# A change to a kernel

A Trainium2 kernel in raw Bass. Each change is traced through the code before it is run; then its result is given, and at the end why.

## The inputs

From the reference program:

~~~python
D_MODEL = 1024
BATCH = 1
SEQ = 512
DEPTH = 2
GRID_W = 64
CTX_LEN = 256
HEAD_DIM = 64
N_HEADS_A = 8
N_KV_A = 2
N_HEADS_B = 8
N_HEADS_C = 8
N_KV_C = 2
MIX_WIDTH = HEAD_DIM * (N_HEADS_A + N_HEADS_B + N_HEADS_C)
Q_BLOCK = 128
NB_ROWS = 8
NB_COLS = 16
WINDOW = 128
ROPE_THETA = 10000.0
EPS = 1e-6
IN_SIZES = (
    N_HEADS_A * HEAD_DIM, N_KV_A * HEAD_DIM, N_KV_A * HEAD_DIM,
    N_HEADS_B * HEAD_DIM, N_HEADS_B * HEAD_DIM, N_HEADS_B * HEAD_DIM,
    N_HEADS_C * HEAD_DIM, N_KV_C * HEAD_DIM, N_KV_C * HEAD_DIM,
    MIX_WIDTH,
)
IN_WIDTH = sum(IN_SIZES)
N_EVEN = (DEPTH + 1) // 2
N_ODD = DEPTH // 2
RNN_WIDTH = D_MODEL // 2
LRU_HEADS = 8
LRU_HEAD_DIM = RNN_WIDTH // LRU_HEADS
LRU_CONV = 4
LRU_C = 8.0
LRU_A_MIN = 0.9
LRU_A_MAX = 0.999
HYENA_WIDTH = D_MODEL // 2
HYENA_ORDER = 2
HYENA_SHORT_CONV = 3
FILTER_EMB = 33
FILTER_HIDDEN = 64
HYENA_DECAY_TARGET = 1e-2
HYENA_FAST_PCT = 0.3
HYENA_SLOW_PCT = 1.5
HYENA_SHIFT = 0.05
CONF_KERNEL = 31
N_MOD = 6
def setup_inputs(seed=0):
    out = dict(first_inputs(seed))
    for name, value in second_inputs(seed + 1).items():
        if name != "x":
            out[name + "_2"] = value
    return out
def setup_inputs(seed=0):
    import zlib
    import numpy as np
    out = dict(_drawn_inputs(seed))
    spreads = {}
    factors = {'q_norm_a': 8.0,
     'k_norm_a': 8.0,
     'rpb_b': 8.0,
     'sink_c': 8.0,
     'conv_a_b_2': 3.457,
     'lru_br_2': 64.0,
     'lru_bi_2': 38.52,
     'conv_b_b_2': 7.634,
     'cf_b1_2': 8.0,
     'cf_dw_b_2': 8.0,
     'cf_ln_g_2': 2.8,
     'cf_ln_b_2': 33.04,
     'cf_b2_2': 24.26,
     'norm2_g_2': 2.72}
    for name, (base, spread) in spreads.items():
        noise = np.random.default_rng([zlib.crc32(name.encode()), seed]).standard_normal(out[name].shape)
        drawn = base * np.exp(spread * noise) if base else spread * noise
        out[name] = __import__('jax').numpy.asarray(drawn.astype(out[name].dtype))
    for name, factor in factors.items():
        out[name] = (out[name] * factor).astype(out[name].dtype)
    return out
~~~

## The kernel

This version passes the check below. Parts that the changes do not touch are left out, as marked.

~~~python
import numpy as np
import concourse.bass as bass
from concourse import mybir
from contextlib import ExitStack
P = 128
D = 1024
KT = D // P
N = 512
NC = 256
NA = N + NC
TT = N // P
DEPTH = 2
HD = 64
# ... lines 14 to 18 left out
RING = 4
RING_MORE = 2
UNIT = 2048
# ... lines 22 to 89 left out
PRODUCTS = [(1, "X"), (2, "Z"), (6, "X"), (5, "Y"), (7, "X"), (3, "Y"), (4, "X")]
# ... lines 91 to 96 left out
BLOCK_PRODUCTS = [1, 2, 6, 5, 7, 3, 4]
BLOCK_K = KT // 2
BLOCK_N = NA // 2
# ... lines 100 to 121 left out
def block_slots(i, tiles):
# ... lines 123 to 125 left out
    total, done, least, before = sum(weight(x) for x in todo[early:]), 0, 0, 0
    out = [(-1, item) for item in todo[:early]]
    for item in todo[early:]:
# ... lines 129 to 134 left out
        before = at
    return out
def inserted(layer, i):
# ... lines 138 to 145 left out
    if kind == "B":
        out = through("k", 2) + through("q", parts) + through("v", 2)
        gates = through("g", parts)
# ... lines 149 to 157 left out
    gates = through("g", parts)
# ... lines 159 to 194 left out
def schedule(layer):
    tiles = 6 if layer == 0 else TT
    steps = [(i, t) for i in range(len(PAIRS)) for t in range(tiles)]
    last = len(steps) - 1
    slots = {n: [] for n in range(-1, last + 1)}
    for i in range(1, len(PAIRS)):
# ... lines 201 to 205 left out
        total, done, least, before = sum(weight(x) for x in todo), 0, 0, None
        for item in todo:
# ... lines 208 to 212 left out
            before = at
# ... lines 214 to 264 left out
SQUARES_BEFORE = {"attention": [KT, 2 * KT], "even": 4 * KT}
class Count:
    def __init__(self):
        self.big = self.pt = self.units = self.steps = 0
# ... lines 269 to 273 left out
    def next(self, name, k=1):
        self.seen[name] = self.seen.get(name, 0) + k
        return self.value(self.seen[name], self.per.get(name, 0))
    def next_big(self):
        self.big += 1
        return self.big - 1
# ... lines 280 to 292 left out
    def fills(self, k):
        return self.value(k + 1, self.per.get("big", 0))
    def over(self, k):
        return self.value(k // 2 + 1, self.per.get("big", 0) // 2)
# ... lines 297 to 314 left out
def build(nc, A):
# ... lines 316 to 322 left out
    MOE_ALL = MOE_UNITS * MOE_PAIRS
    MOE_RING = 16
    MOE_TURN = 2 * MOE_UNITS
    moe_base = [len(first_units), len(first_units) + MOE_ALL + len(second_units)]
    ring_base = [len(first_units), len(first_units) + len(second_units)]
    assert len(second_units) % RING == 0 and MOE_TURN % MOE_RING == 0 and MOE_ALL % MOE_RING == 0
    with ExitStack() as ctx:
# ... lines 330 to 333 left out
        W = sb("W", [P, RING + RING_MORE, UNIT])
# ... lines 335 to 337 left out
        HT = sb("HT", [P, KT, NA])
# ... lines 339 to 343 left out
        EPSC = sb("EPSC", [P, 2])
# ... lines 345 to 351 left out
        BIG = [pb(f"BIG{s}", [P, 1024]) for s in range(2)]
        PT = pb("PT", [P, 1024])
# ... lines 354 to 358 left out
        def vec(name, a, n=1):
            return VEC[:, VOFF[name] + a:VOFF[name] + a + n]
# ... lines 361 to 439 left out
        WIN = W[:, hyena_slots[0], :].rearrange("p (a b) -> p a b", b=N)
        DFT_IN, DFT_OUT = (W[:, hyena_slots[x], :].rearrange("p (a k b) -> p a k b", a=4, k=2) for x in (1, 2))
        SPECTRUM = [x.rearrange("p g s (w n) -> p g w s n", w=2) for x in (KR, KS)]
        OUT_BANKS = [PT[:, 0:N], PT[:, N:2 * N], PJ[0][:, 0:N], PJ[1][:, 0:N]]
        HTF = HT[:, :, :].rearrange("p a b -> p (a b)")
        FS, FD, UT = (HTF[:, x * 2048:(x + 1) * 2048].rearrange("p (a b) -> p a b", b=N) for x in range(3))
        at = Arena()
        CU = at(KT, N)
        CY = at(KT, N)
        CSIG = at(2, N)
        CFT = at(2, N)
# ... lines 451 to 466 left out
        ROW2, ROW3 = (HXT.rearrange("p a b -> p (a b)")[:, x * N:x * N + N] for x in range(2))
        LOGT = ROW2
        assert at.at <= conformer_end
        at.at = conformer_end
        MORE = 6
        W_MORE = at(MORE, UNIT)
# ... lines 473 to 478 stand in the diff
                slot = W[:, (moe_base[0] + m) % RING, :]
            elif m < RING + RING_MORE:
                slot = W[:, m, :]
            elif m < RS_SLOT:
                slot = W_MORE[:, m - RING - RING_MORE, :]
            elif m == RS_SLOT:
# ... lines 485 to 488 left out
        def sem(name):
            return ctx.enter_context(nc.semaphore(name))
# ... lines 491 to 493 left out
        unit_loaded = [sem(f"unit_loaded{s}") for s in range(RING)]
        moe_loaded = [sem(f"moe_loaded{s}") for s in range(MOE_RING)]
        unit_used = sem("unit_used")
        big_filled = sem("big_filled")
        big_free = [sem("big_free0"), sem("big_free1")]
# ... lines 499 to 507 left out
        h_ready = sem("h_ready")
# ... lines 509 to 559 left out
        filt_ready = sem("filt_ready")
        spec_ready = sem("spec_ready")
        filt_summed = sem("filt_summed")
        y_half_filled = sem("y_half_filled")
        ht_read = sem("ht_read")
        y_half_copied = sem("y_half_copied")
        partial_done = sem("partial_done")
# ... lines 567 to 572 stand in the diff
        ln_scaled = sem("ln_scaled")
        cf_add = sem("cf_add")
        router_loaded = sem("router_loaded")
        block_done = sem("block_done")
        probs_ready = sem("probs_ready")
        slots_ready = sem("slots_ready")
        logits_exp = sem("logits_exp")
# ... lines 580 to 583 left out
        BLOCK_TOKENS = XC[:, :, :].rearrange("p a b -> p (a b)")\
            .rearrange("p (x k n) -> p x k n", x=4, n=BLOCK_N)
        ADDED = ARENA_AND_RS[:, ROPE_AT + N:ROPE_AT + N + 3 * BLOCK_K * P]\
            .rearrange("p (x k n) -> p x k n", x=3, n=P)
        def block_uses():
            units, me = [], Count()
            for y, item in enumerate(schedule(0)[1]):
                what = item[0]
                if what == "mm" and item[4] == 0:
                    me.next_pj()
                elif what == "block":
# ... lines 595 to 598 left out
                    if item[4] == BLOCK_K - 1:
# ... lines 600 to 701 left out
        def _(sp):
# ... lines 703 to 705 left out
            def load(n, src):
                if n >= RING:
                    sp.wait_ge(unit_used, n - RING + 1)
                sp.dma_start(W[:, n % RING, :], src).then_inc(unit_loaded[n % RING], 16)
            def experts(layer):
# ... lines 711 to 726 left out
                for m in range(RING):
                    sp.wait_ge(unit_used, base + m - RING + 1)
# ... lines 729 to 751 left out
            for u in range(len(second_units)):
                n = ring_base[0] + u
                before = moe_base[0] + MOE_ALL - (MOE_RING - u if u < RING else RING - u)
                sp.wait_ge(unit_used, before + 1)
                sp.dma_start(W[:, n % RING, :], A["units2"][u]).then_inc(unit_loaded[n % RING], 16)
            experts(1)
            for k in range(KT):
                sp.wait_ge(out_ready, k + 1)
                sp.dma_start(A["out"][:, k, :], HT[:, k, 0:N]).then_inc(out_stored, 16)
            sp.wait_ge(out_stored, 16 * KT)
        @block.gpsimd
        def _(pool):
# ... lines 764 to 787 left out
            def add_weights(u):
                n, (a11, a12, a21, a22) = weights_of(u)
                pool.wait_ge(unit_loaded[n % RING], 16 * (n // RING + 1))
# ... lines 791 to 794 left out
                pool.tensor_tensor(ADDED[:, 0], a21, a22, ALU.add).then_inc(weights_added, 1)
                pool.wait_ge(weights_added, 4 * u + 1)
                pool.tensor_tensor(ADDED[:, 1], ADDED[:, 0], a11, ALU.add).then_inc(weights_added, 1)
                pool.tensor_tensor(a21, a21, a11, ALU.add).then_inc(weights_added, 1)
                pool.wait_ge(weights_added, 4 * u + 2)
                pool.tensor_tensor(ADDED[:, 2], ADDED[:, 1], a12, ALU.add).then_inc(weights_added, 1)
# ... lines 801 to 821 left out
                    load_mod_rows(x)
                else:
                    load_mod_vectors(1)
            pool.wait_ge(h_scaled, 4 * KT)
            pool.dma_start(XC[:, :, N:NA], A["ctx2"]).then_inc(ctx2_loaded, 16)
            pool.wait_ge(mod_made, len(MOD_OPS))
            pool.dma_start(W[:, RING, :], A["lru"]).then_inc(lru_w_loaded, 16)
# ... lines 829 to 834 stand in the diff
            unit = {"n": 0, "open": 0}
            def mm(out, lhsT, rhs, start, stop, skip=False):
                ins = pe.matmul(out, lhsT, rhs, start=start, stop=stop, skip_group_check=skip)
                if unit["open"]:
                    assert not (start and stop)
                    ins.then_inc(unit_used, unit["open"])
                    unit["open"] = 0
                return ins
            def next_unit():
                n = unit["n"]
                unit["n"] += 1
                pe.wait_ge(unit_loaded[n % RING], 16 * (n // RING + 1))
                return W[:, n % RING, :]
            def unit_done():
                unit["open"] += 1
            def mod_rows():
# ... lines 851 to 853 left out
                for x in range(MOD_UNITS):
                    w = next_unit().rearrange("p (k n) -> p k n", k=KT)
                    for half in range(2):
                        for j in range(4):
                            c = 4 * (4 * half + j)
                            last = mm(BIG[k_use % 2][32 * j:32 * j + 32, x * 256:x * 256 + 256],
                                      CCS[:, c:c + 32], w[:, 4 * half + j, :], half == 0, half == 1)
                    unit_done()
# ... lines 862 to 876 left out
            def project(w, cols, src, n, K_TILES=KT, follow=False, last_output=None):
# ... lines 878 to 881 left out
                for k in range(K_TILES):
                    lhsT = w[:, k, cols]
                    if follow:
                        pe.wait_ge(h_ready, me.next("h_ready"))
# ... lines 886 to 889 left out
                if n > N:
                    for k in range(K_TILES):
                        if follow:
                            pe.wait_ge(h_ready, me.next("h_ready"))
# ... lines 894 to 946 left out
            def attention(layer):
# ... lines 948 to 967 left out
                for item in order:
                    what, x = item[0], item[1]
                    if what == "mm":
# ... lines 971 to 982 left out
                        if which == "k" and i == 0:
                            pe.wait_ge(h_ready, me.next("h_ready"))
# ... lines 985 to 992 left out
                    elif what == "block":
                        _, i, which, position, k = item
# ... lines 995 to 1001 left out
                        product = BLOCK_PRODUCTS[position]
                        if k == 0:
                            use = next_pj()
                            if product in (6, 7, 3):
                                pe.wait_ge(weights_added, 4 * block_unit + {6: 2, 7: 3, 3: 4}[product])
                            if block_unit == 0 and product in (6, 7, 4):
                                pe.wait_ge(token_blocks, {6: 2, 7: 3, 4: 4}[product])
                        lower = BLOCK_K + k
# ... lines 1010 to 1152 left out
                for pair, position in PRODUCT_ORDER:
# ... lines 1154 to 1157 left out
                    banks = product_banks(me, pair)
                    product, name = PRODUCTS[position]
# ... lines 1160 to 1192 left out
                    last.then_inc(early_filled if (pair, position) in EARLY else products_filled, 1)
# ... lines 1194 to 1214 left out
            def even_layer():
# ... lines 1216 to 1312 left out
                def rest(w, m, out, conv_uses=None):
                    for k in range(4, KT):
                        if conv_uses:
                            pe.wait_ge(big_free[conv_uses[k - 4] % 2], me.over(conv_uses[k - 4]))
                        last = mm(out, w[:, k, m % 2 * P:m % 2 * P + P], HY[:, k - 4, :], False, k == KT - 1)
# ... lines 1318 to 1325 left out
                unit_done()
# ... lines 1327 to 1329 left out
                unit_done()
# ... lines 1331 to 1334 left out
                unit_done()
# ... lines 1336 to 1339 left out
                for m in range(4):
                    rest(w[m // 2], m, OUT_BANKS[m], conv_uses if m == 0 else None).then_inc(partial_done, 1)
                    if m % 2:
                        unit_done()
                rest(w[2], 4, BIG[k_use % 2][:, 0:N]).then_inc(big_filled, 1)
                for m in range(5, KT):
                    if m == 6:
                        unit_done()
                        w.append(out_units())
                    k_use = me.next_big()
                    pe.wait_ge(big_free[k_use % 2], me.over(k_use - 2))
# ... lines 1351 to 1372 stand in the diff
                last.then_inc(big_filled, 1)
                keep_clock(3)
                norm_sums(N)
                keep_clock(4)
                for u in range(4):
                    w = next_unit().rearrange("p (k n) -> p k n", k=KT)
                    for half in range(2):
                        project(w, slice(half * P, half * P + P), CU, N, follow=u == 0 and half == 0)
                    unit_done()
            def experts(layer):
# ... lines 1383 to 1386 left out
                for k in range(KT):
                    pe.wait_ge(h_ready, me.next("h_ready"))
                    c, e = k % 4 * 32, (layer * KT + k) * N_EXPERTS
                    last = mm(PT[c:c + 32, 0:N], ROUTER[:, e:e + 32], HT[:, k, 0:N], k < 4, k >= 4)
                last.then_inc(pt_filled, 1)
                def token_rows(t):
# ... lines 1393 to 1395 left out
                    for k in range(KT):
                        last = pe.transpose(BIG[k_use % 2][:, k * P:k * P + P], HT[:, k, t * P:t * P + P],
# ... lines 1398 to 1403 left out
                for t in range(TT):
                    last = pe.matmul(PT[:, N + t * 16:N + t * 16 + 16], LOGT[:, t * P:t * P + P], const("sel16"),
# ... lines 1406 to 1442 left out
                halves = []
# ... lines 1444 to 1452 left out
                pe.wait_ge(big_free[halves[0][0]], halves[0][1])
                def expert_pair(done, last_pair):
# ... lines 1455 to 1476 left out
                    def both_experts(out, rows, which):
                        for q in range(4):
                            if which == 0 and q == 2:
                                pe.wait_ge(big_free[halves[1][0]], halves[1][1])
# ... lines 1481 to 1582 left out
        def _(act):
# ... lines 1584 to 1601 left out
            def root_of_mean(n, summed=False):
# ... lines 1603 to 1608 left out
                act.activation(RS[:, 0:n], BIG[k_use % 2][:, 0:n], ACT.Ln, bias=EPSC[:, 0:1],
                               scale=1.0 / (D if summed else 32 * D))\
# ... lines 1611 to 1618 left out
            def attention(layer):
# ... lines 1620 to 1624 left out
                for item in order:
                    what, x = item[0], item[1]
                    if what == "mm":
# ... lines 1628 to 1639 left out
                        if which == "g":
                            act.activation(GATE_T[:, a:b], src, ACT.Tanh, scale=0.5).then_inc(gate_tanh, 1)
                            continue
                        dst = {"k": K[:, kv % 2, :], "q": Q[:, i % 2, :], "v": SQT}[which]
                        scale = HD ** -0.5 if which == "q" and kind != "A" else 1.0
# ... lines 1645 to 1647 left out
                        act.activation(out, src, ACT.Copy, scale=scale).then_inc(pj_free[use[0]], 1)
# ... lines 1649 to 1653 left out
                    elif what == "block":
                        _, i, which, position, k = item
# ... lines 1656 to 1659 left out
                        product = BLOCK_PRODUCTS[position]
# ... lines 1661 to 1677 left out
                        scale = -1.0 if tile else block_scale(i, which)
# ... lines 1679 to 1686 left out
                    elif what == "tanh":
# ... lines 1688 to 1690 left out
                        act.activation(GATE_T, SG[:, x % 2, :], ACT.Tanh, scale=0.5).then_inc(gate_tanh, 1)
# ... lines 1692 to 1698 left out
                    elif what == "v_tokens":
                        for a, b in ((0, 4), (4, 7 if PAIRS[x][0] == "B" else 6)):
# ... lines 1701 to 1703 left out
                            act.activation(V[:, kv % 2, a:b, :].rearrange("p a b -> p (a b)"),
                                           PT[:, bank:bank + (b - a) * P], ACT.Copy).then_inc(t_copied, 1)
                    elif what.startswith("norm_"):
                        n = NA if what == "norm_k" else nq
                        scale, bias = (1.0 / HD, 0) if what == "norm_k" else (1.0, 1)
                        for a, b in ((0, N), (N, n)):
                            if b > a:
                                norm_use = me.next_pj()
                                act.wait_ge(pj_filled, norm_use[2])
                                act.activation(SQT[:, a:b], PJ[norm_use[0]][:, 0:b - a], ACT.Ln,
                                               bias=EPSC[:, bias:bias + 1], scale=scale)\
                                    .then_inc(pj_free[norm_use[0]], 1)
                        act.wait_ge(pj_free[norm_use[0]], norm_use[1] + 1)
                        act.activation(SQT[:, 0:n], SQT[:, 0:n], ACT.Exp, scale=-0.5).then_inc(qk_rs, 1)
# ... lines 1718 to 1734 left out
                    elif what in ("T", "T2"):
# ... lines 1736 to 1738 left out
                        for a in spans:
# ... lines 1740 to 1743 left out
                            act.activation(PTS[:, a:a + w], PT[:, bank:bank + w], ACT.Copy).then_inc(t_copied, 1)
# ... lines 1745 to 1751 left out
            def mod_rows(step):
                k_use = me.next_big()
                act.wait_ge(big_filled, me.fills(k_use))
                act.activation(MODR[:, step, :], BIG[k_use % 2][:, :], ACT.Copy).then_inc(big_free[k_use % 2], 1)
# ... lines 1756 to 1760 left out
            def even_layer():
                act.wait_ge(pads_ready, me.next("pads_ready"))
                act.activation(SPT[:, 0, :], vec("lru_lam", 0, 8), ACT.Abs).then_inc(act_chain, 1)
                act.wait_ge(act_chain, me.next("act_chain"))
                act.activation(SPT[:, 1, :], SPT[:, 0, :], ACT.Exp, scale=-1.0).then_inc(lam_exp, 1)
                act.preload_act_table(ACT.Gelu_apprx_tanh)
                for t in range(4):
                    k_use = me.next_big()
                    act.wait_ge(big_filled, me.fills(k_use))
# ... lines 1770 to 1772 left out
                for t in range(4):
                    k_use = me.next_big()
                    act.wait_ge(big_filled, me.fills(k_use))
# ... lines 1776 to 1778 left out
                def lru_gates_and_decay(t):
# ... lines 1780 to 1783 left out
                    for d in range(2):
                        for g, (dst, name) in enumerate(((LR, "lru_br"), (IX, "lru_bi"))):
# ... lines 1786 to 1791 left out
                            act.wait_ge(big_filled, me.fills(k_use))
                            act.activation(dst[:, d, :], BIG[k_use % 2][:, 0:NA], ACT.Sigmoid,
                                           bias=vec(name, d * 4 + t)).then_inc(big_free[k_use % 2], 1)
# ... lines 1795 to 1809 left out
                for t in range(12):
# ... lines 1811 to 1815 left out
                    act.wait_ge(big_filled, me.fills(k_use))
# ... lines 1817 to 1828 left out
                def first_halves():
                    for _ in range(4):
                        k_use = me.next_big()
                        act.wait_ge(big_filled, me.fills(k_use))
                        act.activation(TA[:, k_use % 2, :], BIG[k_use % 2][:, 0:N], ACT.Copy).then_inc(half_copied, 1)
                def signal_tokens():
                    for half in range(2):
                        k_use = me.next_big()
                        act.wait_ge(big_filled, me.fills(k_use))
                        act.activation(UT[:, 2 * half:2 * half + 2, :],
                                       BIG[k_use % 2][:, :].rearrange("p (a b) -> p a b", b=N), ACT.Copy)\
                            .then_inc(big_free[k_use % 2], 1)
                def raw_spectrum():
                    for x in range(4):
# ... lines 1843 to 1845 left out
                        act.wait_ge(big_filled, me.fills(k_use))
                        act.activation(raw, BIG[k_use % 2][:, :].rearrange("p (a n) -> p a n", n=256), ACT.Copy)\
# ... lines 1848 to 1854 left out
                me.big += 4
                signal_tokens()
                first_halves()
                me.big += 4
                uses = [None] * 4 + list(range(me.big, me.big + 4))
                me.big += 4
                return uses
# ... lines 1862 to 1872 stand in the diff
                mean_use = me.big
                me.big += 1
                for k in range(KT):
                    if k < KT - 1:
                        act.wait_ge(centred, me.next("centred"))
                    else:
                        act.wait_ge(big_free[mean_use % 2], me.over(mean_use))
                    act.activation(HT[:, k, 0:N], CY[:, k, :], ACT.Square).then_inc(squares, 1)
                k_use = me.next_big()
                act.wait_ge(big_filled, me.fills(k_use))
                act.activation(RS[:, 0:N], BIG[k_use % 2][:, 0:N], ACT.Copy).then_inc(big_free[k_use % 2], 1)
                k_use = me.next_big()
                act.wait_ge(big_filled, me.fills(k_use))
                act.activation(RS[:, 0:N], BIG[k_use % 2][:, 0:N], ACT.Ln, bias=EPSC[:, 0:1], scale=1.0 / (32 * D))\
                    .then_inc(big_free[k_use % 2], 1)
                act.wait_ge(big_free[k_use % 2], me.over(k_use))
                act.activation(RS[:, 0:N], RS[:, 0:N], ACT.Exp, scale=-0.5).then_inc(rs_ready, 1)
                act.preload_act_table(ACT.Silu)
                for k in range(KT):
                    act.wait_ge(ln_scaled, me.next("ln_scaled"))
                    act.activation(CU[:, k, :], CY[:, k, :], ACT.Silu, bias=vec("cf_ln_b", k)).then_inc(h_ready, 1)
                uses = list(range(me.big, me.big + KT))
                for k in range(KT):
# ... lines 1896 to 1898 left out
                    act.wait_ge(big_filled, me.fills(k_use))
                    act.activation(CFT[:, k % 2, :], BIG[k_use % 2][:, 0:N], ACT.Identity,
                                   bias=vec("cf_b2", k)).then_inc(cf_add, 1)
                return uses
            def experts(layer):
                for t in range(TT):
                    k_use = me.next_big()
                    act.wait_ge(big_filled, me.fills(k_use))
                    act.activation(HTOK[:, t, :], BIG[k_use % 2][:, :], ACT.Copy).then_inc(big_free[k_use % 2], 1)
# ... lines 1908 to 1912 left out
                def gathered():
                    k_use = me.next_big()
                    act.wait_ge(big_filled, me.fills(k_use))
                    act.activation(XS.rearrange("p a b -> p (a b)"), BIG[k_use % 2][:, :], ACT.Copy)\
                        .then_inc(big_free[k_use % 2], 1)
                for half in range(2):
                    k_use = me.next_big()
                    act.wait_ge(big_filled, me.fills(k_use))
                    act.activation(XS[:, 4 * half:4 * half + 4, :].rearrange("p a b -> p (a b)"),
                                   BIG[k_use % 2][:, 0:512], ACT.Copy).then_inc(big_free[k_use % 2], 1)
                def expert_pair(last_pair):
                    me.pt += 1
                    k_use = me.next_big()
                    act.wait_ge(big_filled, me.fills(k_use))
# ... lines 1927 to 1930 left out
                    act.activation(HXT.rearrange("p a b -> p (a b)"), PT[:, :], ACT.Copy).then_inc(pt_free, 1)
# ... lines 1932 to 1935 left out
                    act.activation(YK[:, 0:512], BIG[k_use % 2][:, 0:512], ACT.Copy).then_inc(y_half_copied, 1)
                    act.wait_ge(big_filled, me.fills(k_use))
                    act.activation(YK[:, 512:1024], BIG[k_use % 2][:, 512:1024], ACT.Copy).then_inc(big_free[k_use % 2], 1)
# ... lines 1939 to 1946 left out
            act.activation(CCS[:, 0:32], vec("cvec", 0, 32), ACT.Silu).then_inc(cvec_ready, 1)
# ... lines 1948 to 1950 left out
            for k in range(KT):
                act.activation(HT[:, k, :], XC[:, k, :], ACT.Square).then_inc(squares, 1)
# ... lines 1953 to 1971 left out
        def _(dve):
# ... lines 1973 to 1992 left out
            def add_squares(n, m, before):
                if m >= 2:
                    dve.wait_ge(squares, before + m)
# ... lines 1996 to 2013 left out
            def add_gated(n, gates, before, tiles=range(KT)):
                for m in tiles:
                    k_use = me.next_big()
                    dve.wait_ge(big_filled, me.fills(k_use))
# ... lines 2018 to 2023 left out
            def block_tokens():
                dve.wait_ge(h_ready, 2 * KT)
                b11, b12 = HT[:, 0:BLOCK_K, 0:BLOCK_N], HT[:, 0:BLOCK_K, BLOCK_N:NA]
                b21, b22 = HT[:, BLOCK_K:KT, 0:BLOCK_N], HT[:, BLOCK_K:KT, BLOCK_N:NA]
                t1, t2, t3, t4 = (BLOCK_TOKENS[:, x] for x in range(4))
                dve.tensor_tensor(t1, b11, b12, ALU.subtract).then_inc(token_blocks, 1)
                dve.wait_ge(token_blocks, 1)
                dve.scalar_tensor_tensor(t2, b22, -1.0, t1, ALU.mult, ALU.subtract).then_inc(token_blocks, 1)
                dve.tensor_tensor(t3, b22, b12, ALU.subtract).then_inc(token_blocks, 1)
                dve.wait_ge(token_blocks, 2)
                dve.scalar_tensor_tensor(t4, t2, -1.0, b21, ALU.mult, ALU.subtract).then_inc(token_blocks, 1)
            def attention(layer):
# ... lines 2036 to 2041 left out
                for item in order:
# ... lines 2043 to 2060 left out
                    elif what == "block":
                        _, i, which, position, k = item
                        if which == "kv" and (position, k) == (0, 0):
                            kv += 1
                        if k == 0:
                            before, use = use, me.next_pj()
                        product = BLOCK_PRODUCTS[position]
# ... lines 2068 to 2071 left out
                        if product in (2, 7):
                            dve.wait_ge(pj_free[before[0]], before[1] + 1)
                        dve.wait_ge(pj_filled, use[2])
                        scale = -1.0 if tile else block_scale(i, which)
# ... lines 2076 to 2152 left out
            def outputs_from_products(layer, nq):
                n = nq // 2
                before = SQUARES_BEFORE["attention"][layer]
# ... lines 2156 to 2180 left out
                t1, t2, t3, t4 = (token_sum(x, n) for x in range(4))
# ... lines 2182 to 2199 left out
            def maximum(layer, i, h, t, c):
# ... lines 2201 to 2224 left out
                dve.tensor_reduce(STAT[:, c:c + 1], out[:, a:b], AX.X, ALU.max, negate=True).then_inc(max_ready, 1)
# ... lines 2226 to 2232 left out
            def even_layer():
                for t in range(4):
                    k_use = me.next_big()
                    dve.wait_ge(big_filled, me.fills(k_use))
# ... lines 2237 to 2239 left out
                    convolve(CXC[:, t, :], CXR[:, t, :], NC, 4, lambda j: vec("conv_a_w", j * 4 + t),
                             vec("conv_a_b", t)).then_inc(xa_ready, 1)
# ... lines 2242 to 2303 left out
                for t in range(12):
# ... lines 2305 to 2311 left out
                    convolve(HY[:, t, :], HYR[:, t % 2, :], N, 3, lambda j: vec("conv_b_w", j * 12 + t),
                             vec("conv_b_b", t)).then_inc(hy_ready, 1)
# ... lines 2314 to 2317 left out
                dve.wait_ge(unit_loaded[window_at % RING], 16 * (window_at // RING + 1))
# ... lines 2319 to 2321 left out
                def filters():
                    for t in range(TT):
                        k_use = me.next_big()
                        dve.wait_ge(big_filled, me.fills(k_use))
# ... lines 2326 to 2352 left out
                def fold_raw(first_use):
                    for x in range(4):
# ... lines 2355 to 2357 left out
                        dve.wait_ge(big_free[(first_use + x) % 2], me.over(first_use + x))
# ... lines 2359 to 2361 left out
                def signal_spectrum():
# ... lines 2363 to 2366 left out
                    for g in range(2):
                        for half in range(2):
# ... lines 2369 to 2381 left out
                            dve.tensor_tensor(out[:, 1, :], zr[:, 0, :], zr[:, 1, :], ALU.subtract)
                            dve.tensor_tensor(out[:, 2, :], ur[:, 0, :], ur[:, 1, :], ALU.subtract)
                            dve.tensor_tensor(out[:, 3, :], ur[:, 0, :], ur[:, 1, :], ALU.add).then_inc(spec_ready, 1)
                            dve.wait_ge(spec_ready, me.next("spec_ready"))
                def back_to_tokens(o):
                    for c in range(4):
                        k_use = me.next_big()
                        dve.wait_ge(big_filled, me.fills(k_use))
                        u = HY[:, c, :].rearrange("p (m r) -> p r m", r=2)
                        link(dve.scalar_tensor_tensor(u, u, vec("filt_bias", o * 4 + c),
# ... lines 2392 to 2400 left out
                first_use = me.big
                me.big += 4
                back_to_tokens(0)
                fold_raw(first_use)
                me.big += 2
                signal_spectrum()
                back_to_tokens(1)
                for m in range(4):
                    dve.wait_ge(partial_done, m + 1)
                    dve.scalar_tensor_tensor(XC[:, m, 0:N], OUT_BANKS[m], mod(2, 2, m, 0), XC[:, m, 0:N],
# ... lines 2411 to 2423 stand in the diff
                        lo, hi = max(0, -s) * GRID_W, (ROWS - max(0, s)) * GRID_W
                        ins = dve.scalar_tensor_tensor(CY[:, j, lo:hi], CU[:, j, lo + s * GRID_W:hi + s * GRID_W],
                                                       vec("cf_dw_w", (s + TAPS) * KT + j), CY[:, j, lo:hi],
                                                       ALU.mult, ALU.add)
                        if s == shifts[-1]:
                            ins.then_inc(dw_ready, 1)
# ... lines 2430 to 2433 left out
                dve.wait_ge(big_filled, me.fills(k_use))
# ... lines 2435 to 2441 left out
                for k in range(KT):
                    dve.scalar_tensor_tensor(CY[:, k, :], CY[:, k, :], vec("cf_ln_g", k), RS[:, 0:N],
                                             ALU.mult, ALU.mult).then_inc(ln_scaled, 1)
                for m in range(KT):
# ... lines 2446 to 2448 left out
                    dve.scalar_tensor_tensor(XC[:, m, 0:N], CFT[:, m % 2, :], mod(3, 2, m, 0), XC[:, m, 0:N],
                                             ALU.mult, ALU.add).then_inc(big_free[k_use % 2], 1)
            def experts(layer):
# ... lines 2452 to 2455 left out
                dve.tensor_copy(LOGT, PT[:, 0:N]).then_inc(pt_free, 1)
# ... lines 2457 to 2461 left out
                dve.tensor_tensor(PROBS, logits, top.unsqueeze(2).to_broadcast([P, TT, N_EXPERTS]),
                                  ALU.subtract).then_inc(pt_free, 1)
# ... lines 2464 to 2498 left out
                def expert_pair(these, following):
# ... lines 2500 to 2503 left out
                    dve.tensor_copy(GSCAT, PT[:, 0:N]).then_inc(pt_free, 1)
# ... lines 2505 to 2508 left out
                    dve.wait_ge(big_filled, me.fills(k_use))
# ... lines 2510 to 2515 left out
                    for m2 in range(4):
                        k_use = me.next_big()
                        dve.wait_ge(big_filled, me.fills(k_use))
# ... lines 2519 to 2568 left out
    half = HD // 2
# ... lines 2570 to 2609 left out
def lay_out(x):
# ... lines 2611 to 2617 left out
    vec = {
# ... lines 2619 to 2635 left out
        vec[name] = np.zeros((P, 1), f32)
# ... lines 2637 to 2719 left out
    bias = np.concatenate(tables, axis=3)
# ... lines 2721 to 2749 left out
~~~

## The check

Each version is built for the chip and then run in the instruction-level simulator with its race detector on. The run must end, and the outputs must be finite and agree with the reference within bounds. A version can fail by a data race, a semaphore race, a deadlock, NaN or inf, wrong values, a read of memory that it has not written, or a refusal by the build. The simulator fills memory that was never written with NaN and refuses most reads of bytes that still belong to an earlier tile.

## Change 1, to the kernel above

~~~diff
--- before.py
+++ after.py
@@ -473,6 +473,14 @@
         RS_SLOT = RING + RING_MORE + MORE
         RS_PLACE = ARENA_AND_RS[:, at.at:at.at + UNIT]
         HT_ALL = HT[:, :, :].rearrange("p a b -> p (a b)")
+        CF_SPARE = W_MORE.rearrange("p a b -> p (a b)")
+        CF_HALF = N // 2
+        CF_TOKENS = CF_SPARE[:, 0:4 * BLOCK_K * CF_HALF].rearrange("p (x k n) -> p x k n", x=4, n=CF_HALF)
+        CF_ADDED = CF_SPARE[:, 4 * BLOCK_K * CF_HALF:4 * BLOCK_K * CF_HALF + 3 * BLOCK_K * P]\
+            .rearrange("p (x k n) -> p x k n", x=3, n=P)
+        def cf_banks(first_big, j):
+            big, z = BIG[(first_big + j) % 2], j % 2 * N
+            return {"X": big[:, 0:CF_HALF], "Y": big[:, N:N + CF_HALF], "Z": PT[:, z:z + CF_HALF]}
         def moe_slot(m):
             m %= MOE_RING
             if m < RING:
@@ -567,6 +575,13 @@
         partial_added = sem("partial_added")
         half_copied = sem("half_copied")
         glu_sig = sem("glu_sig")
+        cf_tokens = sem("cf_tokens")
+        cf_weights = sem("cf_weights")
+        cf_filled = sem("cf_filled")
+        cf_read_act = sem("cf_read_act")
+        cf_read_dve = sem("cf_read_dve")
+        cf_summed = sem("cf_summed")
+        glu_done = sem("glu_done")
         dw_base = sem("dw_base")
         dw_ready = sem("dw_ready")
         centred = sem("centred")
@@ -829,6 +844,21 @@
             pool.dma_start(W[:, RING + 1, :], A["filt_w3"]).then_inc(filt_w_loaded, 16)
             pool.wait_ge(h_ready, KT * 6)
             pool.dma_start(FSMALL, A["filt_small"]).then_inc(hyena_loaded, 16)
+            for j in range(1, KT):
+                n = ring_base[0] + j
+                w = W[:, n % RING, :].rearrange("p (k n) -> p k n", k=KT)
+                a11, a12, a21, a22 = (w[:, r * BLOCK_K:r * BLOCK_K + BLOCK_K, c * P:c * P + P] for c in range(2) for r in range(2))
+                pool.wait_ge(unit_loaded[n % RING], 16 * (n // RING + 1))
+                if j == 1:
+                    pool.wait_ge(cf_tokens, 1)
+                else:
+                    pool.wait_ge(cf_filled, len(BLOCK_PRODUCTS) * (j - 2) + 6)
+                pool.tensor_tensor(CF_ADDED[:, 0], a21, a22, ALU.add).then_inc(cf_weights, 1)
+                pool.wait_ge(cf_weights, 4 * (j - 1) + 1)
+                pool.tensor_tensor(CF_ADDED[:, 1], CF_ADDED[:, 0], a11, ALU.add).then_inc(cf_weights, 1)
+                pool.tensor_tensor(a21, a21, a11, ALU.add).then_inc(cf_weights, 1)
+                pool.wait_ge(cf_weights, 4 * (j - 1) + 2)
+                pool.tensor_tensor(CF_ADDED[:, 2], CF_ADDED[:, 1], a12, ALU.add).then_inc(cf_weights, 1)
         @block.tensor
         def _(pe):
             me = Count()
@@ -1351,22 +1381,70 @@
                     partial(w[m // 2], m, BIG[k_use % 2][:, 0:N])
                     rest(w[m // 2], m, BIG[k_use % 2][:, 0:N]).then_inc(big_filled, 1)
                 unit_done()
+            def conformer_blocks(j, w, first_use):
+                before, each = j - 1, len(BLOCK_PRODUCTS)
+                banks = cf_banks(first_use, j)
+                for position, product in enumerate(BLOCK_PRODUCTS):
+                    name = {1: "X", 2: "Z", 6: "X", 5: "Y", 7: "X", 3: "Y", 4: "X"}[product]
+                    if product == 1 and before >= 2:
+                        pe.wait_ge(cf_read_act, 5 * (before - 2) + 5)
+                    elif product == 1:
+                        pe.wait_ge(big_free[(first_use + j) % 2], me.over(first_use + j - 2))
+                    elif product == 2 and before >= 2:
+                        pe.wait_ge(cf_read_dve, 2 * (before - 2) + 1)
+                    elif product == 6:
+                        pe.wait_ge(cf_read_act, 5 * before + 1)
+                        pe.wait_ge(cf_weights, 4 * before + 2)
+                    elif product == 5 and before >= 2:
+                        pe.wait_ge(cf_read_dve, 2 * (before - 2) + 2)
+                    elif product == 7:
+                        pe.wait_ge(cf_read_act, 5 * before + 2)
+                        pe.wait_ge(cf_weights, 4 * before + 3)
+                    elif product == 3:
+                        pe.wait_ge(cf_read_act, 5 * before + 3)
+                        pe.wait_ge(cf_weights, 4 * before + 4)
+                    elif product == 4:
+                        pe.wait_ge(cf_read_act, 5 * before + 4)
+                    if before == 0 and product in (6, 7, 4):
+                        pe.wait_ge(cf_tokens, {6: 2, 7: 3, 4: 4}[product])
+                    for k in range(BLOCK_K):
+                        lower = BLOCK_K + k
+                        if product == 1:
+                            lhsT, rhs = w[:, k, 0:P], HT[:, k, 0:CF_HALF]
+                        elif product == 2:
+                            lhsT, rhs = w[:, lower, 0:P], HT[:, lower, 0:CF_HALF]
+                        elif product == 3:
+                            lhsT, rhs = CF_ADDED[:, 2, k, :], HT[:, lower, CF_HALF:N]
+                        elif product == 4:
+                            lhsT, rhs = w[:, lower, P:2 * P], CF_TOKENS[:, 3, k, :]
+                        elif product == 7:
+                            lhsT, rhs = w[:, k, P:2 * P], CF_TOKENS[:, 2, k, :]
+                        else:
+                            lhsT, rhs = CF_ADDED[:, product - 5, k, :], CF_TOKENS[:, product - 5, k, :]
+                        last = mm(banks[name], lhsT, rhs, k == 0 and product in (1, 2, 5),
+                                  k == BLOCK_K - 1, skip=product in (6, 7, 3, 4))
+                    last.then_inc(cf_filled, 1)
             def conformer():
                 for j in range(KT):
                     w = next_unit().rearrange("p (k n) -> p k n", k=KT)
-                    k_use = me.next_big()
-                    if k_use >= 2:
-                        pe.wait_ge(big_free[k_use % 2], me.over(k_use - 2))
+                    if j:
+                        conformer_blocks(j, w, first_use)
+                        unit_done()
+                        continue
+                    first_use = me.next_big()
+                    pe.wait_ge(big_free[first_use % 2], me.over(first_use - 2))
                     for half in range(2):
                         for k in range(KT):
-                            if j == 0 and half == 0:
+                            if half == 0:
                                 pe.wait_ge(h_ready, me.next("h_ready"))
-                            last = mm(BIG[k_use % 2][:, half * N:half * N + N], w[:, k, half * P:half * P + P],
+                            last = mm(BIG[first_use % 2][:, half * N:half * N + N], w[:, k, half * P:half * P + P],
                                       HT[:, k, 0:N], k == 0, k == KT - 1)
                     last.then_inc(big_filled, 1)
                     unit_done()
                 k_use = me.next_big()
                 pe.wait_ge(big_free[k_use % 2], me.over(k_use - 2))
+                pe.wait_ge(cf_read_act, 5 * (KT - 1))
+                pe.wait_ge(cf_read_dve, 2 * (KT - 1))
                 for k in range(KT):
                     pe.wait_ge(dw_ready, me.next("dw_ready"))
                     last = mm(BIG[k_use % 2][:, 0:N], const("ones"), CY[:, k, 0:N], k == 0, k == KT - 1)
@@ -1862,11 +1940,30 @@
             def conformer():
                 act.preload_act_table(ACT.Sigmoid)
                 for j in range(KT):
-                    k_use = me.next_big()
-                    act.wait_ge(big_filled, me.fills(k_use))
-                    act.activation(CSIG[:, j % 2, :], BIG[k_use % 2][:, N:1024], ACT.Sigmoid,
-                                   bias=vec("cf_b1", KT + j)).then_inc(glu_sig, 1)
-                    act.wait_ge(big_free[k_use % 2], me.over(k_use))
+                    if j == 0:
+                        k_use = me.next_big()
+                        act.wait_ge(big_filled, me.fills(k_use))
+                        act.activation(CSIG[:, j % 2, :], BIG[k_use % 2][:, N:1024], ACT.Sigmoid,
+                                       bias=vec("cf_b1", KT + j)).then_inc(glu_sig, 1)
+                    else:
+                        banks, filled = cf_banks(k_use, j), len(BLOCK_PRODUCTS) * (j - 1)
+                        act.wait_ge(cf_filled, filled + 1)
+                        act.activation(CU[:, j, 0:CF_HALF], banks["X"], ACT.Identity, bias=vec("cf_b1", j))\
+                            .then_inc(cf_read_act, 1)
+                        act.wait_ge(cf_filled, filled + 3)
+                        act.activation(CU[:, j, CF_HALF:N], banks["X"], ACT.Identity, bias=vec("cf_b1", j))\
+                            .then_inc(cf_read_act, 1)
+                        act.wait_ge(cf_filled, filled + 4)
+                        act.activation(CFT[:, j % 2, 0:CF_HALF], banks["Y"], ACT.Copy, scale=-1.0).then_inc(cf_read_act, 1)
+                        act.wait_ge(cf_filled, filled + 5)
+                        act.activation(CFT[:, j % 2, CF_HALF:N], banks["X"], ACT.Copy, scale=-1.0).then_inc(cf_read_act, 1)
+                        act.wait_ge(cf_summed, j)
+                        act.activation(CSIG[:, j % 2, CF_HALF:N], CFT[:, j % 2, 0:CF_HALF], ACT.Sigmoid,
+                                       bias=vec("cf_b1", KT + j))
+                        act.wait_ge(cf_filled, filled + 7)
+                        act.activation(CSIG[:, j % 2, 0:CF_HALF], banks["X"], ACT.Sigmoid, bias=vec("cf_b1", KT + j),
+                                       scale=-1.0).then_inc(cf_read_act, 1)
+                    act.wait_ge(glu_done, j + 1)
                     act.activation(CY[:, j, :], CU[:, j, :], ACT.Identity, bias=vec("cf_dw_b", j),
                                    scale=vec("cf_dw_w", TAPS * KT + j)).then_inc(dw_base, 1)
                 act.preload_act_table_set("natural_log_exp_and_others")
@@ -2411,13 +2508,43 @@
                                              ALU.mult, ALU.add).then_inc(partial_added, 1)
                     add_squares(N, m, SQUARES_BEFORE["even"])
                 add_gated(N, lambda m, c: mod(2, 2, m, c), SQUARES_BEFORE["even"], range(4, KT))
+            def conformer_tokens():
+                dve.wait_ge(h_ready, 8 * KT)
+                b11, b12 = HT[:, 0:BLOCK_K, 0:CF_HALF], HT[:, 0:BLOCK_K, CF_HALF:N]
+                b21, b22 = HT[:, BLOCK_K:KT, 0:CF_HALF], HT[:, BLOCK_K:KT, CF_HALF:N]
+                t1, t2, t3, t4 = (CF_TOKENS[:, x] for x in range(4))
+                dve.tensor_tensor(t1, b11, b12, ALU.subtract).then_inc(cf_tokens, 1)
+                dve.wait_ge(cf_tokens, 1)
+                dve.scalar_tensor_tensor(t2, b22, -1.0, t1, ALU.mult, ALU.subtract).then_inc(cf_tokens, 1)
+                dve.tensor_tensor(t3, b22, b12, ALU.subtract).then_inc(cf_tokens, 1)
+                dve.wait_ge(cf_tokens, 2)
+                dve.scalar_tensor_tensor(t4, t2, -1.0, b21, ALU.mult, ALU.subtract).then_inc(cf_tokens, 1)
             def conformer():
+                conformer_tokens()
                 for j in range(KT):
-                    k_use = me.next_big()
-                    dve.wait_ge(big_filled, me.fills(k_use))
-                    dve.wait_ge(glu_sig, me.next("glu_sig"))
-                    dve.scalar_tensor_tensor(CU[:, j, :], BIG[k_use % 2][:, 0:N], vec("cf_b1", j),
-                                             CSIG[:, j % 2, :], ALU.add, ALU.mult).then_inc(big_free[k_use % 2], 1)
+                    if j == 0:
+                        k_use = me.next_big()
+                        dve.wait_ge(big_filled, me.fills(k_use))
+                        dve.wait_ge(glu_sig, me.next("glu_sig"))
+                        dve.scalar_tensor_tensor(CU[:, j, :], BIG[k_use % 2][:, 0:N], vec("cf_b1", j),
+                                                 CSIG[:, j % 2, :], ALU.add, ALU.mult).then_inc(big_free[k_use % 2], 1)
+                        dve.wait_ge(big_free[k_use % 2], me.over(k_use)).then_inc(glu_done, 1)
+                    else:
+                        banks, filled = cf_banks(k_use, j), len(BLOCK_PRODUCTS) * (j - 1)
+                        halves = [CU[:, j, half * CF_HALF:half * CF_HALF + CF_HALF] for half in range(2)]
+                        dve.wait_ge(cf_read_act, 5 * (j - 1) + 1)
+                        dve.wait_ge(cf_filled, filled + 2)
+                        dve.tensor_tensor(halves[0], halves[0], banks["Z"], ALU.add).then_inc(cf_read_dve, 1)
+                        dve.wait_ge(cf_read_act, 5 * (j - 1) + 4)
+                        gates = CFT[:, j % 2, :]
+                        dve.tensor_tensor(gates[:, 0:CF_HALF], gates[:, 0:CF_HALF], gates[:, CF_HALF:N], ALU.add)\
+                            .then_inc(cf_summed, 1)
+                        dve.wait_ge(cf_filled, filled + 6)
+                        dve.tensor_tensor(halves[1], halves[1], banks["Y"], ALU.add).then_inc(cf_read_dve, 1)
+                        dve.wait_ge(cf_read_dve, 2 * (j - 1) + 2)
+                        dve.wait_ge(cf_read_act, 5 * (j - 1) + 5)
+                        dve.tensor_tensor(CU[:, j, :], CU[:, j, :], CSIG[:, j % 2, :], ALU.mult).then_inc(glu_done, 1)
+                        dve.wait_ge(glu_done, j + 1)
                     dve.wait_ge(dw_base, me.next("dw_base"))
                     shifts = [s for s in range(-TAPS, TAPS + 1) if s]
                     for s in shifts:
~~~

### Trace

1. Hunks in order.
 - Hunk 1: names only. `CF_TOKENS` and `CF_ADDED` overlay `W_MORE`; `cf_banks` gives X and Y in the two banks of one BIG, and Z in one bank of PT.
 - Hunk 2: seven semaphores.
 - Hunk 3 (Pool): weight sums for units j=1..7, with `a21` rewritten inside the W ring.
 - Hunk 4 (PE): `conformer_blocks` replaces 16 full matmuls per unit for j≥1; BIG uses fall from 8 to 1.
 - Hunk 5 (ACT): five PSUM reads per unit.
 - Hunk 6 (DVE): token differences, sums and the gate product.

2. Space: tokens take 4·4·256 = 4096 elements and sums 3·4·128 = 1536, so 5632 of the 12288 in `W_MORE` (6·2048). The views stay in bounds.

3. Is the algebra right, given that no host layout changes? The slices make s11 = `w[0:4, 0:P]`, s12 = `w[4:8, 0:P]`, s21 and s22 the gate columns. Tokens: t1 = b11−b12, t2 = −(b22+b11−b12), t3 = b22−b12, t4 = b22+b11−b12−b21.
 - X after product 1 plus Z: s11·b11 + s12·b21, the first value half.
 - X after product 6 plus final Y: s11·b11 − (s21+s22+s11)(b22+b11−b12) + (s21+s22)(b11−b12) + (s21+s22+s11+s12)·b22 = s11·b12 + s12·b22, the second value half.
 - X after product 7: −s21·b11 − s22(b22+b11−b12). Negated and added to −Y after product 5, which is (s21+s22)(b12−b11), it gives s21·b12 + s22·b22. That goes to `CSIG[..., CF_HALF:N]`, correct.
 - X after product 4: −(s21·b11 + s22·b21). `scale=-1.0` with the bias gives the first gate half.
 All four blocks are right with unsigned weights.

4. Pool chain. For j=1, `cf_weights` goes 1 (S1), 2 (S1+a11), 3 (a21 in place), 4 (+a12). The in-place write follows the wait for 1, so S1 has read the old a21. PE: product 6 waits 4·before+2, which also covers product 5's S1; product 7 waits +3 and product 3 +4. Reuse: j=2 waits `cf_filled` 6, the first six products of j=1, the sixth being product 3, the last reader of CF_ADDED. At j=7 it waits 41 = 7·5+6. Closed.

5. Who else holds those bytes? Expert weights of layer 0 were in `W_MORE`. DVE begins after `dve.wait_ge(h_ready, 8 * KT)`. Counts fit: two attention layers and the even layer at 2·KT each, the router KT, the conformer KT; Pool's own `KT * 6` agrees. The conformer's h needs the finished expert outputs, hence PE's reads. Pool waits `cf_tokens` 1, behind the same point. Could the next experts' loads arrive early? `experts(1)` follows the second_units loop on SP; its u=11 waits for unit_used = moe_base+MOE_ALL+8, carried by the first "ones" matmul after j=7. The Trainium skill's tensor page has matmuls complete in program order, so all CF reads are over.

6. W ring. Pool's `n = ring_base[0] + j` equals SP's numbering with u=j. Slot refill waits for unit_used from the following unit's first matmul. Pool's last read of the slot precedes product 3 through `cf_weights`, so the refill is ordered behind Pool too.

7. PSUM at j=1: X, Y in BIG[(f+1)%2] after `big_free` for use f−1; Z in PT columns 512:768. Is PT free? PE has passed all h_ready waits of j=0, which depend on the experts' PT reads. j=2: BIG[f%2] after over(f), incremented by DVE after its read and, via glu_sig, ACT's. j=3: product 1 waits act 5, product 2 dve 1, product 5 dve 2: all reads of j=1, same banks. j=7: act 25, dve 9 and 10, the reads of j=5. Inside a unit, product 6 waits act +1, product 7 +2, product 3 +3 (Y), product 4 +4. DVE reads final Y while PE writes X, a different bank. DVE reads Z in a bank PE next writes two units on. No same-bank overlap.

8. Accumulation flags: `k == 0 and product in (1, 2, 5)` clears X, Z and Y once each; the three are in different banks, so no clear touches another's bits. Products 6, 7, 3, 4 add on set bits, M being the full 128.

9. ACT and DVE, j=1: ACT reads at cf_filled 1, 3, 4, 5; DVE adds Z after act 1 and filled 2, sums the gates after act 4, and gives cf_summed 1. ACT then writes the upper CSIG with no increment; the later act 5 follows it on ACT's strict FIFO queue, and the existing spectrum code signals the last of several writes likewise. DVE's product waits dve 2 and act 5. Reuse of CSIG and CFT at j+2 follows ACT's `glu_done` wait. CY is written after glu_done j+1. At j=7 the values are act 35, dve 14, glu_done 8.

10. `dve.wait_ge(...).then_inc(glu_done, 1)` at j=0: does a sequencer increment run ahead? The PSUM page warns of that on a nop, but this instruction first waits for the engine-attached `big_free` increment, so CU is complete.

11. Cycle test: product 6 needs ACT read 1, which needs product 1 and ACT finishing j=0; that needs DVE's glu_done 1, which needs only tokens, big_filled and glu_sig. The gate sum needs products up to 7, none waiting on that sum. Pool needs tokens and earlier products. No loop.

12. Counters: PE, ACT and DVE each take one BIG use, then the mean use f+1. It is in j=7's bank, and PE waits act 35 and dve 14 first. The shift of parity by 7 reaches the experts; their BIG lines are partly left out, but those printed index by k_use % 2.

13. Weighing: the riskiest access is the overlay on W_MORE, closed by h_ready 8·KT before and unit_used after. No fault follows from the printed lines; residual risk lies in hidden expert loads and parity. The forecast is a pass.

Verdict before the run: it passes the check (chance of passing: 80 in 100).

### Result

The version passed the check. It also gave the right result on a Trainium2 chip.

## Why change 1 passed

A near version failed with a data race:

~~~text
PsumBankConflict: PSUM bank conflict (core 0): Activation READ(BIG1) and the earlier PE WRITE(BIG1) both use PSUM bank 2, partitions 0-31, and nothing orders them: the earlier instruction is PE instruction #6005 and engine Activation is only synchronized with PE instructions through #5998.
Prior Instruction I-9028 :  PE Matmult wait:S[dw_ready]>=7 out=[dt.float32@BIG1_set:[[1024, 128], [1, 512]]] in=[dt.float32@ARENA_set+7168:[[24768, 128], [1, 512]], dt.float32@CONST_set+256:[[1810, 128], [1, 128]]] start_tensor_calc=False stop_tensor_calc=False tile_size=(128, 128) tile_position=(0, 0) 
[cut]
~~~

From that version to this one:

~~~diff
--- before.py
+++ after.py
@@ -1444,4 +1444,6 @@
                 k_use = me.next_big()
                 pe.wait_ge(big_free[k_use % 2], me.over(k_use - 2))
+                pe.wait_ge(cf_read_act, 5 * (KT - 1))
+                pe.wait_ge(cf_read_dve, 2 * (KT - 1))
                 for k in range(KT):
                     pe.wait_ge(dw_ready, me.next("dw_ready"))
~~~

The place most easily broken is the handover from unit j=7 to the mean sum. After the change `first_use` is the conformer's only counted BIG use before the mean, so the mean is use `first_use + 1`, the same BIG buffer as `cf_banks(first_use, 7)`. Its own `pe.wait_ge(big_free[k_use % 2], me.over(k_use - 2))` asks about use `first_use - 1` and was met before unit j=1. The `dw_ready` waits do not help: matmuls k=0 to 6 need only tiles 0 to 6, while ACT may still be reading X of unit 7.

The near version lacks `pe.wait_ge(cf_read_act, 5 * (KT - 1))`, that is 35, and `pe.wait_ge(cf_read_dve, 2 * (KT - 1))`, 14. Its message names an Activation read of BIG1 and a PE write, the "ones" matmul waiting for `dw_ready` 7, in bank 2. The read is likely the unit-7 gate Sigmoid, ordered only behind product 4. With 35 awaited, all ACT reads are over. The message does not name the DVE wait.

In the kernel before the change each unit took its own BIG use, so the mean fell in unit 6's buffer and `big_free` guarded it. The rule, in the message and the PSUM skill page: two engines must not touch one PSUM bank and quadrant unordered.

The trace in hindsight. Step 12 decided it: it saw that the mean use f+1 "is in j=7's bank" and that PE waits for act 35 and dve 14 first, which are the two lines the near version lacks. Steps 7 to 9 recount correctly: at j=7 the reuse waits are act 25 and dve 9 and 10, and the final values are 35, 14 and 8. The parts of steps 5, 7 and 12 that concern expert loads, PT reads and the parity shift in the experts rested on left-out lines; the passing simulator and chip runs show no fault there.

To carry over. When a change makes several PSUM uses bypass a rotating buffer's counter, find which bank the next counted use falls in, and check that its writer waits for every uncounted read of that bank.
